# A change to a kernel

A Trainium2 kernel in Tile for eight cores. Each change is traced through the code before it is run; then its result is given, and at the end why.

## The inputs

From the reference program:

~~~python
D_MODEL = 1024
BATCH = 1
SEQ = 256
DEPTH = 2
MOBA_HEADS = 8
MOBA_HEAD_DIM = 64
MOBA_WIDTH = MOBA_HEADS * MOBA_HEAD_DIM
MOBA_BLOCK = 256
MOBA_TOPK = 3
ROPE_THETA = 10000.0
RET_HEADS = 4
RET_QK_DIM = 128
RET_V_DIM = 256
RET_QK_WIDTH = RET_HEADS * RET_QK_DIM
RET_V_WIDTH = RET_HEADS * RET_V_DIM
RET_CHUNK = 256
PEER_N_KEYS = 128
PEER_N_EXPERTS = PEER_N_KEYS * PEER_N_KEYS
PEER_HEADS = 8
PEER_KEY_DIM = 256
PEER_TOPK = 16
PEER_TOKEN_CHUNK = 128
DN_ALPHA = (2.0 * DEPTH) ** 0.25
DN_BETA = (8.0 * DEPTH) ** -0.25
LN_EPS = 1e-5
NEG = -1e30
IN_SIZES = (MOBA_WIDTH, MOBA_WIDTH, MOBA_WIDTH, RET_QK_WIDTH, RET_QK_WIDTH, RET_V_WIDTH, RET_V_WIDTH, D_MODEL, D_MODEL)
IN_WIDTH = sum(IN_SIZES)
SPLIT_POINTS = tuple(int(v) for v in np.cumsum(IN_SIZES)[:-1])
kernel_name = 'hybrid_moba_retnet_peer_deepnorm'
_drawn_inputs = setup_float32
def setup_float32(seed: int = 0) -> dict:
    key = jax.random.key(0)
    ks = jax.random.split(key, 14)
    f32 = jnp.float32
    offsets = np.concatenate([[0], np.cumsum(IN_SIZES)])
    col_scale = np.ones((IN_WIDTH,), np.float32)
    col_scale[offsets[2]:offsets[3]] = DN_BETA
    col_scale[offsets[5]:offsets[6]] = DN_BETA
    x = jax.random.normal(ks[0], (BATCH, SEQ, D_MODEL), f32)
    w_in = jax.random.normal(ks[1], (DEPTH, D_MODEL, IN_WIDTH), f32) * (D_MODEL ** -0.5) * jnp.asarray(col_scale)
    w_moba_out = jax.random.normal(ks[2], (DEPTH, MOBA_WIDTH, D_MODEL), f32) * (MOBA_WIDTH ** -0.5) * DN_BETA
    w_ret_out = jax.random.normal(ks[3], (DEPTH, RET_V_WIDTH, D_MODEL), f32) * (RET_V_WIDTH ** -0.5) * DN_BETA
    w_out = jax.random.normal(ks[4], (DEPTH, D_MODEL, D_MODEL), f32) * (D_MODEL ** -0.5) * DN_BETA
    ln1_g = 1.0 + 0.02 * jax.random.normal(ks[5], (DEPTH, D_MODEL), f32)
    ln1_b = 0.02 * jax.random.normal(ks[6], (DEPTH, D_MODEL), f32)
    peer_w_query = jax.random.normal(ks[7], (DEPTH, D_MODEL, PEER_HEADS * PEER_KEY_DIM), f32) * (D_MODEL ** -0.5)
    peer_sub_keys = jax.random.normal(ks[8], (DEPTH, 2, PEER_N_KEYS, PEER_KEY_DIM // 2), f32) * ((PEER_KEY_DIM // 2) ** -0.5)
    peer_u = jax.random.normal(ks[9], (DEPTH, PEER_N_EXPERTS, D_MODEL), f32) * (D_MODEL ** -0.5)
    peer_v = jax.random.normal(ks[10], (DEPTH, PEER_N_EXPERTS, D_MODEL), f32) * DN_BETA
    ln2_g = 1.0 + 0.02 * jax.random.normal(ks[11], (DEPTH, D_MODEL), f32)
    ln2_b = 0.02 * jax.random.normal(ks[12], (DEPTH, D_MODEL), f32)
    return {'x': x, 'w_in': w_in, 'w_moba_out': w_moba_out, 'w_ret_out': w_ret_out, 'w_out': w_out,
            'ln1_g': ln1_g, 'ln1_b': ln1_b, 'peer_w_query': peer_w_query, 'peer_sub_keys': peer_sub_keys,
            'peer_u': peer_u, 'peer_v': peer_v, 'ln2_g': ln2_g, 'ln2_b': ln2_b}
def setup_float32(seed=0):
    import zlib
    import numpy as np
    out = dict(_drawn_inputs(seed))
    spreads = {}
    factors = {}
    for name, (base, spread) in spreads.items():
        noise = np.random.default_rng([zlib.crc32(name.encode()), seed]).standard_normal(out[name].shape)
        drawn = base * np.exp(spread * noise) if base else spread * noise
        out[name] = __import__('jax').numpy.asarray(drawn.astype(out[name].dtype))
    for name, factor in factors.items():
        out[name] = (out[name] * factor).astype(out[name].dtype)
    return out
def setup_inputs():
    return {k: jnp.asarray(v).astype(jnp.bfloat16) for k, v in setup_float32(0).items()}
~~~

## The kernel

This version passes the check below. Parts that the changes do not touch are left out, as marked.

~~~python
import math
import numpy as np
import ml_dtypes
import concourse.bass as bass
from concourse import mybir
from concourse.kernels.custom_comms import mesh
BF = mybir.dt.bfloat16
F32 = mybir.dt.float32
U16 = mybir.dt.uint16
A = mybir.AluOpType
F = mybir.ActivationFunctionType
X = mybir.AxisListType.X
GROUPS = [list(range(8))]
DEPTH = 2
ALPHA = (2.0 * DEPTH) ** 0.25
EPS = 1e-5
I32 = mybir.dt.int32
CANDS = ((0, 2, 16), (2, 4, 8), (4, 8, 4), (8, 16, 1))
NC = sum((a1 - a0) * n for a0, a1, n in CANDS)
NEG = -1e30
C2 = 0.3755048
K1 = -1.25210483 / C2
K0 = 1.87660024 / C2
def input_shard_spec():
    every = ("core_a", "core_b", "hbm")
    return {"peer_u": (None, every, None), "peer_v": (None, every, None)}
def _tables():
# ... lines 28 to 42 left out
    code = [a * 16 + c for a0, a1, n in CANDS for a in range(a0, a1) for c in range(n)]
    ints = np.concatenate([np.arange(128), np.arange(128), np.array(code)]).astype(np.int32)
    small = np.concatenate([np.eye(128), mask, sel.sum(0)], axis=1).astype(b)
    return dict(rope=tab, decay=decay.reshape(4, 2, 128, 256).transpose(0, 2, 1, 3).reshape(4, 128, 512).astype(np.float32),
                sel=sel.astype(b), small=small, ints=np.tile(ints[None], (128, 1)))
def kernel(tc, ins, outs):
# ... lines 49 to 53 left out
    ET = mybir.EngineType
    with ExitStack() as es:
# ... lines 56 to 62 left out
        def mm():
            return pm.tile([128, 512], F32, name="mm")
        def ut():
            return pu.tile([128, 1024], BF, name="ut")
        small = cp.tile([128, 656], BF, name="small")
        ident, mask, selq = small[:, 0:128], small[:, 128:640], small[:, 640:656]
        onesb = cp.tile([128, 128], BF, name="onesb")
# ... lines 70 to 72 left out
        def after(dma, ins):
            tc.add_manual_dep(dma.ins, ins.ins.name, mybir.DependencyInfo(mybir.DependencyClass.Sync, mybir.DependencyReason.DATA), reason="pace")
        def paced(dma, cost=0.8, gate=None, window=2.5):
            if gate is not None:
                after(dma, gate)
            left = window - cost
            for old, c in reversed(recent):
                left -= c
                if left < 0:
                    after(dma, old)
                    break
            recent.append((dma, cost))
            return dma
        xin = [sp.tile([128, 1024], BF, name=f"xin{t}", tag=("P0", "P1")[t]) for t in range(2)]
        for t in range(2):
            nc.sync.dma_start(out=xin[t][:], in_=ins["x"][0].rearrange("(r h i) d -> h r i d", h=2, i=16)[t])
        W = [dict() for _ in range(DEPTH)]
        def load_mixer(l, load):
            w = W[l]
            wi = ins["w_in"][l]
            def cols(c0, n):
                return wi[:, bass.ds(c0, n)].rearrange("(c p) n -> p c n", p=128)
            a = wp.tile([128, 8, 384], BF, name="wA")
            w["A"] = a
# ... lines 97 to 100 left out
            b = wp.tile([128, 8, 448], BF, name="wB")
# ... lines 102 to 110 left out
        def load_g(l, load):
            wi = ins["w_in"][l]
            g = wp.tile([128, 8, 256], BF, name="wG")
            W[l]["G"] = g
            def cols(c0, n):
                return wi[:, bass.ds(c0, n)].rearrange("(c p) n -> p c n", p=128)
            load(nc.sync.dma_start(out=g[:, :, 0:128], in_=cols(4608 + pid * 128, 128)), 1.4)
            load(nc.sync.dma_start(out=g[:, :, 128:256], in_=cols(5632 + pid * 128, 128)), 1.4)
        def load_outs(l, load):
            w = W[l]
            ro = wp.tile([128, 8, 128], BF, name="wRO")
            w["RO"] = ro
            load(nc.sync.dma_start(out=ro[:], in_=ins["w_ret_out"][l][:, bass.ds(pid * 128, 128)].rearrange("(c p) n -> p c n", p=128)), 1.4)
            mo = wp.tile([128, 8, 128], BF, name="wMO")
            w["MO"] = mo
            for k in range(2):
                load(nc.sync.dma_start(out=mo[k * 64:(k + 1) * 64], in_=ins["w_moba_out"][l][:, bass.ds(pid * 128, 128)].rearrange("(c p) n -> p c n", p=64)))
            if l > 0:
                load_wo(l, load)
        def load_wo(l, load):
            wo = wp.tile([128, 1024], BF, name="wO")
            W[l]["O"] = wo
            load(nc.sync.dma_start(out=wo[:], in_=ins["w_out"][l][bass.ds(pid * 128, 128), :]))
        def load_q(l, gate=None):
            w = W[l]
            wq = wp.tile([128, 8, 256], BF, name="wQ")
            w["Q"] = wq
            for k in range(2):
                paced(nc.sync.dma_start(out=wq[:, 4 * k:4 * k + 4], in_=ins["peer_w_query"][l][k * 512:(k + 1) * 512, bass.ds(pid * 256, 256)].rearrange("(c p) n -> p c n", p=128)), gate=gate if k == 0 else None)
        def load_k(l, load):
            w = W[l]
            sk = wp.tile([128, 2, 128], BF, name="wK")
            w["K"] = sk
            load(nc.sync.dma_start(out=sk[:], in_=ins["peer_sub_keys"][l].rearrange("k p d -> p k d")))
        def load_u(l, k0, k1, gate=None):
            us = W[l].setdefault("U", [])
            for k in range(k0, k1):
                u = up.tile([128, 1024], BF, name="wU")
                us.append(u)
                paced(nc.sync.dma_start(out=u[:], in_=ins["peer_u"][l][k * 128:(k + 1) * 128]), gate=gate if k == k0 else None)
        def load_v(l, k0, k1, gate=None):
            if k0 == 0:
                W[l]["V"] = wp.tile([128, 16, 1024], BF, name="wV")
            for k in range(k0, k1):
                paced(nc.sync.dma_start(out=W[l]["V"][:, k], in_=ins["peer_v"][l][k * 128:(k + 1) * 128]), gate=gate if k == k0 else None)
        def gating(ins_):
            gates = [ins_]
            def load(dma, cost=0.8):
                return paced(dma, cost, gates.pop() if gates else None, 3.3)
            return load
        def free_load(dma, cost=0):
            return dma
        nc.scalar.dma_start(out=small[:, 0:128], in_=tabs["small"][:, 0:128])
        rope = cp.tile([128, 2, 288], F32, name="rope")
        sines = cp.tile([128, 2, 192], F32, name="sines")
        decay = cp.tile([128, 2, 256], F32, name="decay")
        nc.sync.dma_start(out=sines[:].rearrange("p t c -> p (t c)"), in_=tabs["rope"][:, :])
        load_mixer(0, free_load)
        lnrow = cp.tile([64, 128], BF, name="lnrow")
# ... lines 170 to 179 left out
        sel = cp.tile([128, 16], BF, name="sel")
        ints = cp.tile([128, 256 + NC], I32, name="ints")
        iotaj = cp.tile([128, 128, 4], BF, name="iotaj")
        nc.gpsimd.iota(iotaj[:], [[1, 128], [0, 4]], base=0, channel_multiplier=0, allow_small_or_imprecise_dtypes=True)
        iota16 = cp.tile([128, 16, 16], BF, name="iota16")
        nc.gpsimd.iota(iota16[:], [[1, 16], [0, 16]], base=0, channel_multiplier=0, allow_small_or_imprecise_dtypes=True)
        ones = cp.tile([128, 128], F32, name="ones")
        nc.vector.memset(ones[:], 1.0 / 1024.0)
        scrap = cp.tile([128, 2], F32, name="scrap")
        mhalf = cp.tile([128, 2], F32, name="mhalf")
        nc.vector.memset(mhalf[:], -0.5)
        nc.vector.memset(scrap[:, bass.ds(pv % 2, 1)], 0.0)
        def warm(n, rhs):
            ps = mm()
            for _ in range(n):
                nc.tensor.matmul(ps[:, 0:rhs.shape[-1]], ident, rhs, start=True, stop=True)
        mqk_ = cp.tile([128, 2, 256], BF, name="mqk")
        nc.gpsimd.memset(mqk_[64:128], 0.0)
        idle = cp.tile([128, 512], BF, name="idle")
# ... lines 199 to 202 left out
        xc = sp.tile([128, 8, 256], BF, name="xc", tag="ohi")
# ... lines 204 to 211 left out
        ln = cp.tile([128, 64], F32, name="ln")
        xs0 = sp.tile([128, 2, 8, 16], F32, name="xo")
        def late_setup():
            for h in range(2):
                nc.vector.tensor_copy(xs0[:, h], xc[:, :, bass.ds(h * 128 + pv * 16, 16)])
            ps = ut()
            nc.tensor.transpose(ps[:, 0:64], lnrow[:], ident[:64, :64])
            nc.vector.tensor_copy(ln[:], ps[:, 0:64])
            gains = ln[:].rearrange("p (n g) -> p n g", n=2)[:, :, 0:16]
            nc.vector.tensor_scalar(out=gains, in0=gains, scalar1=C2, scalar2=None, op0=A.mult)
        def lnpar(which, l):
            o = which * 16 + l * 8
            return ln[:, o:o + 8]
        def transpose_keys(l):
            ps = ut()
            for k in range(2):
                nc.tensor.transpose(ps[:, k * 128:(k + 1) * 128], W[l]["K"][:, k], ident)
            kt = wp.tile([128, 2, 128], BF, name="wKT")
            W[l]["KT"] = kt
            nc.scalar.copy(kt[:].rearrange("p k e -> p (k e)"), ps[:, 0:256])
        todo = []
        def fill(n, engines="a"):
            for k in range(n):
                if not todo:
                    return
                l, i = todo.pop(0)
                if i == 0:
                    W[l]["UT"] = wp.tile([128, 8, 16, 128], BF, name="wUT")
                ps = ut()
                for c in range(8):
                    nc.tensor.transpose(ps[:, c * 128:(c + 1) * 128], W[l]["U"][i][:, c * 128:(c + 1) * 128], ident)
                src = ps[:].rearrange("p (c e) -> p c e", c=8)
                (nc.vector.tensor_copy if engines[k % len(engines)] == "v" else nc.scalar.copy)(W[l]["UT"][:, :, i], src)
        def allgather(out, in_, pattern, stream):
            mesh.tile_mesh_allgather_device(tc, out, in_, pattern, replica_groups=GROUPS, stream=stream)
        def alltoall(out, in_, stream, pattern=None):
            mesh.tile_mesh_alltoall_device(tc, out, in_, pattern, replica_groups=GROUPS, stream=stream)
        def mixer(l, xt, xall, xs):
            w = W[l]
            vv = sp.tile([128, 2, 320], BF, name="vv")
            sg = sp.tile([128, 2, 128], F32, name="sg")
            t12s = [sp.tile([128, 2, 384], BF, name=f"t12_{t}", tag=f"P{t}") for t in range(2)]
            th = sp.tile([128, 2, 128], F32, name="th", tag="tky0")
            qkT = sp.tile([128, 2, 256], BF, name="qkT")
            mqk = mqk_
            sT = sp.tile([128, 2, 256], BF, name="sT")
            pay = sp.tile([128, 384], BF, name="pay")
            aps, bps = [None] * 2, [None] * 2
            def proj_a(t, o=0, n=384, c0=0, c1=8):
                if o == 0 and c0 == 0:
                    aps[t] = [mm()] * 3
                elif l > 0 and t == 1:
                    aps[t] = aps[t][0:o // 128] + [mm()] * 2
                ps = aps[t][o // 128]
                for c in range(c0, c1):
                    nc.tensor.matmul(ps[:, o:o + n], xt(t, c), w["A"][:, c, o:o + n], start=(c == 0), stop=(c == 7))
            def rope_halves(t):
                am = aps[t][2][:, 256:384].rearrange("p (h s j) -> p h s j", h=2, s=2)
                def halves(i):
                    return t12s[t][:, i, 256:384].rearrange("p (h s j) -> p h s j", h=2, s=2)
                nc.vector.tensor_tensor(out=halves(0), in0=am, in1=rope[:, t, 192:224].unsqueeze(1).unsqueeze(1).to_broadcast([128, 2, 2, 32]), op=A.mult)
                nc.vector.tensor_tensor(out=halves(1)[:, :, ::-1], in0=am,
                                        in1=rope[:, t, 224:288].rearrange("p (s j) -> p s j", s=2).unsqueeze(1).to_broadcast([128, 2, 2, 32]), op=A.mult)
            def rope_pairs(t, b0, b1):
                n = b1 - b0
                ar = aps[t][b0][:, b0 * 128:b1 * 128].rearrange("p (b j s) -> p b j s", b=n, s=2)
                def pairs(i):
                    return t12s[t][:, i, b0 * 128:b1 * 128].rearrange("p (b j s) -> p b j s", b=n, s=2)
                nc.vector.tensor_tensor(out=pairs(0), in0=ar, in1=rope[:, t, 0:64].unsqueeze(1).unsqueeze(3).to_broadcast([128, n, 64, 2]), op=A.mult)
                nc.vector.tensor_tensor(out=pairs(1)[:, :, :, ::-1], in0=ar,
                                        in1=rope[:, t, 64:192].rearrange("p (j s) -> p j s", s=2).unsqueeze(1).to_broadcast([128, n, 64, 2]), op=A.mult)
            def sum_moba(t):
                pm_ = mm()
                for b in range(2):
                    for i in range(2):
                        nc.tensor.matmul(pm_[0:64, b * 128:(b + 1) * 128], t12s[t][:, i, 256 + b * 64:320 + b * 64], ident, start=(i == 0), stop=(i == 1))
                nc.scalar.copy(mqk[0:64, :, t * 128:(t + 1) * 128], pm_[0:64, 0:256].rearrange("p (b r) -> p b r", b=2))
            def sum_ret(t):
                pr = mm()
                for b in range(2):
                    for i in range(2):
                        nc.tensor.matmul(pr[:, b * 128:(b + 1) * 128], t12s[t][:, i, b * 128:(b + 1) * 128], ident, start=(i == 0), stop=(i == 1))
                nc.vector.tensor_copy(qkT[:, :, t * 128:(t + 1) * 128], pr[:, 0:256].rearrange("p (b r) -> p b r", b=2))
            def proj_b(t, o=0, n=448, c0=0, c1=8):
                if o == 0 and c0 == 0:
                    bps[t] = mm()
                for c in range(c0, c1):
                    nc.tensor.matmul(bps[t][:, o:o + n], xt(t, c), w["B"][:, c, o:o + n], start=(c == 0), stop=(c == 7))
            def values(t):
                nc.scalar.copy(vv[:, t], bps[t][:, 0:320])
            def silu_a(t):
                nc.scalar.activation(th[:, t], bps[t][:, 320:448], F.Tanh, scale=0.5)
            def silu_b(t):
                nc.vector.scalar_tensor_tensor(out=sg[:, t], in0=th[:, t], scalar=1.0, in1=bps[t][:, 320:448], op0=A.add, op1=A.mult)
            mS, mp, mz, mdg, mpt, mpT = ([None] * 2 for _ in range(6))
            def scores(t):
                mS[t] = S = mm()
                nc.tensor.matmul(S[:, 0:256], mqk[:, 0, t * 128:(t + 1) * 128], mqk[:, 1, :], start=True, stop=False)
                nc.tensor.matmul(S[:, 0:256], ident, mask[:, t * 256:(t + 1) * 256], start=False, stop=True)
            def expo(t):
                n = 256
                nm = sp.tile([128, 1], F32, name=f"nm{t}")
                nc.vector.tensor_reduce(out=nm[:], in_=mS[t][:, 0:n], axis=X, op=A.max, negate=True)
                mp[t] = sp.tile([128, 256], BF, name=f"p{t}")
                mz[t] = sp.tile([128, 1], F32, name=f"z{t}")
                nc.scalar.activation(mp[t][:, 0:n], mS[t][:, 0:n], F.Exp, bias=nm[:], accum_out=mz[t][:])
            rzs = [None] * 2
            def inverse(t):
                rzs[t] = sp.tile([128, 1], F32, name=f"rz{t}")
                nc.vector.reciprocal(rzs[t][:], mz[t][:])
            def diag(t):
                mdg[t] = sp.tile([128, 128], BF, name=f"dg{t}")
                nc.scalar.activation(mdg[t][:], ident, F.Copy, scale=rzs[t][:])
            def probs(t):
                mpt[t] = pt = mm()
                for k in range(2):
                    nc.tensor.matmul(pt[:, k * 128:(k + 1) * 128], mp[t][:, k * 128:(k + 1) * 128], mdg[t][:], start=True, stop=True)
                mpT[t] = sp.tile([128, 256], BF, name=f"pT{t}")
                nc.scalar.copy(mpT[t][:], pt[:, 0:256])
            def attend(t, py):
                for k in range(2):
                    nc.tensor.matmul(py[0:64, t * 128:(t + 1) * 128], vv[:, k, 256:320], mpT[t][:, k * 128:(k + 1) * 128], start=(k == 0), stop=(k == 1))
                nc.scalar.copy(pay[t * 64:(t + 1) * 64, 256:384], py[0:64, t * 128:(t + 1) * 128])
            def ret_scores():
                sps = mm()
                for m in range(2):
                    nc.tensor.matmul(sps[:, m * 256:(m + 1) * 256], qkT[:, 1, m * 128:(m + 1) * 128], qkT[:, 0, :], start=True, stop=True)
                return sps
            def ret_decay(sps):
                sv = sps[:].rearrange("p (m c) -> p m c", m=2)
                for t in range(2):
                    cs = slice(t * 128, (t + 1) * 128)
                    nc.vector.tensor_tensor(out=sT[:, :, cs], in0=sv[:, :, cs], in1=decay[:, :, cs], op=A.mult)
            mv = sp.tile([128, 2, 2], F32, name="mv")
            yps = [None] * 2
            def ret_y(t):
                yps[t] = yp = mm()
                for m in range(2):
                    nc.tensor.matmul(yp[:, 0:256], sT[:, m, t * 128:(t + 1) * 128], vv[:, m, 0:256], start=(m == 0), stop=(m == 1))
            sts = [None] * 2
            def ret_bn(t):
                sts[t] = sp.tile([128, 6], F32, name=f"st{t}")
                nc.vector.bn_stats(sts[t][:], yps[t][:, 0:256])
            rs = sp.tile([128, 2], F32, name="rs")
            def ret_rs():
                for t in range(2):
                    nc.vector.bn_aggr(mv[:, t], sts[t][:])
                ve = sp.tile([128, 2], F32, name="ve")
                nc.vector.tensor_scalar(out=ve[:], in0=mv[:, :, 1], scalar1=EPS, scalar2=None, op0=A.add)
                nc.gpsimd.tensor_tensor(out=rs[:], in0=ve[:], in1=mhalf[:], op=A.pow)
            def ret_norm():
                yr0s = []
                for t in range(2):
                    yr0 = sp.tile([128, 128], F32, name=f"yr0{t}")
                    yr0s.append(yr0)
                    nc.vector.scalar_tensor_tensor(out=yr0[:], in0=yps[t][:, bass.ds((pv % 2) * 128, 128)], scalar=mv[:, t, 0:1], in1=sg[:, t], op0=A.subtract, op1=A.mult)
                psT = ut()
                for t in range(2):
                    yr = sp.tile([128, 128], BF, name=f"yr{t}")
                    nc.vector.tensor_scalar(out=yr[:], in0=yr0s[t][:], scalar1=rs[:, t:t + 1], scalar2=0.5, op0=A.mult, op1=A.mult)
                    nc.tensor.transpose(psT[:, t * 128:(t + 1) * 128], yr[:], ident)
                return nc.vector.tensor_copy(pay[:, 0:256], psT[:, 0:256])
            gp = [None]
            def gate(b, c0=0, c1=8):
                if b == 0 and c0 == 0:
                    gp[0] = mm()
                last = None
                for c in range(c0, c1):
                    last = nc.tensor.matmul(gp[0][:, b * 256:(b + 1) * 256], w["G"][:, c, b * 128:(b + 1) * 128], xall(c), start=(c == 0), stop=(c == 7))
                return last
            if l == 0:
                for b in range(2):
                    for t in range(2):
                        proj_a(t, b * 128, 128)
                        rope_pairs(t, b, b + 1)
                    warm(9, ident)
                for t in range(2):
                    proj_a(t, 256, 128)
                    rope_halves(t)
                for t in range(2):
                    sum_ret(t)
                for t in range(2):
                    sum_moba(t)
                proj_b(0, 0, 320)
                values(0)
                sps = ret_scores()
                proj_b(1, 0, 320)
                values(1)
                ret_decay(sps)
                scores(0)
                scores(1)
                expo(0)
                expo(1)
                ret_y(0)
                ret_y(1)
                proj_b(0, 320, 128)
                silu_a(0)
                proj_b(1, 320, 128)
                gate(0, 0, 2)
                ret_bn(0)
                inverse(0)
                diag(0)
                silu_a(1)
                ret_bn(1)
                inverse(1)
                diag(1)
                ret_rs()
                silu_b(0)
                silu_b(1)
                probs(0)
                probs(1)
                gate(0, 2, 4)
            else:
                proj_a(0, c1=6)
                yield
                proj_a(0, c0=6)
                rope_pairs(0, 0, 2)
                yield
                sum_ret(0)
                proj_b(0)
                yield
                rope_halves(0)
                sum_moba(0)
                values(0)
                silu_a(0)
                proj_a(1, 0, 128)
                rope_pairs(1, 0, 1)
                proj_a(1, 128, 128)
                rope_pairs(1, 1, 2)
                silu_b(0)
                proj_a(1, 256, 128)
                sum_ret(1)
                rope_halves(1)
                proj_b(1, 0, 320, c1=4)
                sps = ret_scores()
                sum_moba(1)
                proj_b(1, 0, 320, c0=4)
                scores(0)
                scores(1)
                values(1)
                ret_decay(sps)
                expo(0)
                expo(1)
                ret_y(0)
                ret_y(1)
                proj_b(1, 320, 128)
                gate(0, 0, 4)
                silu_a(1)
                ret_bn(0)
                inverse(0)
                diag(0)
                ret_bn(1)
                inverse(1)
                diag(1)
                ret_rs()
                silu_b(1)
                probs(0)
                probs(1)
            attend(0, mm())
            attend(1, mm())
            sent = ret_norm()
            ag = sp.tile([128, 8, 384], BF, name="agy", tag="G")
            allgather(ag[:], pay[:], "R p f -> S p R f", "a")
            if l == 0:
                paced(nc.sync.dma_start(out=sel[:], in_=tabs["sel"][bass.ds(pid, 1)].rearrange("o p c -> p (o c)")), 0.1, sent)
                load_wo(0, paced)
                load_u(0, 0, 4)
            else:
                load_u(l, 9, 12, sent)
                load_q(l)
            if l > 0:
                fill(1, "v")
            gate(0, 4, 8)
            gate(1)
            if l == 0:
                late_setup()
            transpose_keys(l)
            xa = sp.tile([128, 2, 8, 16], F32, name="xa")
            nc.vector.tensor_scalar(out=xa[:], in0=xs[:], scalar1=ALPHA, scalar2=None, op0=A.mult)
            if l == 0:
                warm(5, small[:, 128:640])
            tg = sp.tile([128, 512], F32, name="tg", tag="wsend")
            nc.scalar.activation(tg[:], gp[0][:], F.Tanh, scale=0.5)
            if l > 0:
                fill(2, "av")
            ba = [mm(), mm()]
            for R in range(8):
                for t in range(2):
                    nc.tensor.matmul(ba[t][:, 0:128], w["MO"][t * 64:(t + 1) * 64, R], ag[t * 64:(t + 1) * 64, R, 256:384], start=(R == 0), stop=(R == 7))
            br = [mm(), mm()]
            for t in range(2):
                for R in range(8):
                    nc.tensor.matmul(br[t][:, 0:128], w["RO"][:, R], ag[:, R, t * 128:(t + 1) * 128], start=(R == 0), stop=(R == 7))
            g12 = sp.tile([128, 512], F32, name="g12", tag="wrecv0")
            g1, g2 = g12[:, 0:256], g12[:, 256:512]
            mg = sp.tile([128, 2, 8, 16], BF, name="mg")
            for t in range(2):
                cs = slice(t * 128, (t + 1) * 128)
                nc.vector.scalar_tensor_tensor(out=g1[:, cs], in0=tg[:, cs], scalar=1.0, in1=ba[t][:, 0:128], op0=A.add, op1=A.mult)
            for t in range(2):
                cs = slice(t * 128, (t + 1) * 128)
                nc.vector.scalar_tensor_tensor(out=g2[:, cs], in0=tg[:, 256 + t * 128:384 + t * 128], scalar=1.0, in1=br[t][:, 0:128], op0=A.add, op1=A.mult)
                nc.vector.tensor_tensor(out=mg[:, t].rearrange("p r i -> p (r i)"), in0=g1[:, cs], in1=g2[:, cs], op=A.add)
            ms = sp.tile([128, 2, 1024], BF, name="ms", tag="wsend")
            mr = sp.tile([128, 2, 1024], BF, name="mr", tag="wrecv1")
            for p in range(2):
                for n0, n1, copy in (((0, 512, nc.scalar.copy), (512, 1024, nc.vector.tensor_copy)),
                                     ((0, 512, nc.scalar.copy), (512, 768, nc.vector.tensor_copy), (768, 1024, nc.scalar.copy)))[p]:
                    op = mm()
                    nc.tensor.matmul(op[:, 0:n1 - n0], mg[:, p].rearrange("p r i -> p (r i)"), w["O"][:, n0:n1], start=True, stop=True)
                    got = copy(ms[:, p, n0:n1], op[:, 0:n1 - n0])
                alltoall(mr[:, p], ms[:, p], "bc"[p], "R (S q) n -> S (R q) n")
            if l == 0:
                load_u(0, 4, 9, got)
                load_q(0)
                load_u(0, 9, 10)
            else:
                load_u(l, 12, 16, got)
            fill(3, "vaa") if l else fill(4, "va")
            zt = sp.tile([128, 2, 8, 16], F32, name="zt")
            def fetch(p):
                mx = mm()
                for c in range(8):
                    got = nc.tensor.matmul(mx[:, c * 16:c * 16 + 16], mr[:, p, c * 128:(c + 1) * 128], selq, start=True, stop=True)
                nc.vector.scalar_tensor_tensor(out=zt[:, p].rearrange("p c i -> p (c i)"), in0=mx[:, 0:128], scalar=0.5, in1=xa[:, p].rearrange("p c i -> p (c i)"), op0=A.mult, op1=A.add)
                return got
            yield zt, fetch
        def layernorm(z, H, gi, bi, l, x, hi, tag, between, fetch=None):
            n = 16 * H
            def bi_(a):
                return a.unsqueeze(2).to_broadcast([128, H, 8, 16])
            def bc_(a):
                return a.unsqueeze(1).unsqueeze(3).to_broadcast([128, H, 8, 16])
            sq = sp.tile([128, H, 8, 16], BF, name="lnsq" + tag)
            part = sp.tile([128, H, 16], F32, name="lnpart" + tag)
            for h in range(H):
                got = fetch(h) if fetch else None
                nc.scalar.activation(sq[:, h], z[:, h], F.Square)
                nc.vector.tensor_reduce(out=part[:, h], in_=z[:, h].rearrange("p c i -> p i c"), axis=X, op=A.add)
            if H == 2:
                nc.scalar.activation(scrap[:], mhalf[:], F.Gelu_apprx_tanh)
            yield
            sps = mm()
            m = sps[:, 0:n].rearrange("p (h i) -> p h i", h=H)
            e2 = sps[:, 32:32 + n].rearrange("p (h i) -> p h i", h=H)
            nc.tensor.matmul(sps[:, 0:n], ones[:], part[:].rearrange("p h i -> p (h i)"), start=True, stop=True)
            for c in range(8):
                nc.tensor.matmul(sps[:, 32:32 + n], onesb, sq[:, :, c, :], start=(c == 0), stop=(c == 7))
            v = sp.tile([128, H, 16], F32, name="lnv" + tag)
            y = sp.tile([128, H, 16], F32, name="lny" + tag)
            a = sp.tile([128, H, 16], F32, name="lna" + tag)
            d = sp.tile([128, H, 8, 16], F32, name="lnd" + tag)
            nc.vector.tensor_copy(a[:], m)
            nc.vector.tensor_tensor(out=y[:], in0=a[:], in1=a[:], op=A.mult)
            nc.vector.tensor_tensor(out=d[:], in0=z, in1=bi_(a[:]), op=A.subtract)
            nc.vector.scalar_tensor_tensor(out=v[:], in0=e2, scalar=EPS, in1=y[:], op0=A.add, op1=A.subtract)
            nc.vector.tensor_scalar(out=y[:].bitcast(I32), in0=v[:].bitcast(I32), scalar1=-0.5, scalar2=float(0x5f3759df), op0=A.mult, op1=A.add)
            nc.vector.tensor_tensor(out=a[:], in0=y[:], in1=y[:], op=A.mult)
            nc.vector.tensor_tensor(out=a[:], in0=a[:], in1=v[:], op=A.mult)
            nc.gpsimd.tensor_tensor(out=d[:], in0=d[:], in1=bc_(lnpar(gi, l)), op=A.mult)
            nc.vector.scalar_tensor_tensor(out=a[:], in0=a[:], scalar=K1, in1=a[:], op0=A.add, op1=A.mult)
            nc.vector.scalar_tensor_tensor(out=y[:], in0=a[:], scalar=K0, in1=y[:], op0=A.add, op1=A.mult)
            nc.vector.tensor_tensor(out=d[:], in0=d[:], in1=bi_(y[:]), op=A.mult)
            nc.vector.tensor_tensor(out=hi, in0=d[:], in1=bc_(lnpar(bi, l)), op=A.add)
            yield
            between()
            yield nc.vector.tensor_tensor(out=x, in0=d[:], in1=bc_(lnpar(bi, l)), op=A.add)
        def topk(l, p, Ss, pays):
            ky = sp.tile([128, 256], F32, name=f"tky{p}")
            k2 = sp.tile([128, 2, 128], F32, name=f"tk2{p}")
            v = sp.tile([128, 2, 16], F32, name=f"tv{p}")
            nc.vector.scalar_tensor_tensor(out=ky[:].bitcast(I32), in0=Ss[p][:, 0:256].bitcast(I32), scalar=-128, in1=ints[:, 0:256], op0=A.bitwise_and, op1=A.bitwise_or)
            yield
# ... lines 585 to 592 left out
            cd = sp.tile([128, NC], F32, name=f"tcd{p}")
# ... lines 594 to 601 left out
            ixi = sp.tile([128, 2, 16], I32, name=f"tixi{p}")
            fin = sp.tile([128, 16], F32, name=f"tfin{p}")
            c2 = sp.tile([128, NC], F32, name=f"tc2{p}")
            nc.vector.max(fin[:, 0:8], cd[:])
            nf = sp.tile([128, 1], F32, name=f"tnf{p}")
            nc.vector.tensor_scalar(out=ixi[:].rearrange("p s k -> p (s k)"), in0=v[:].rearrange("p s k -> p (s k)").bitcast(I32), scalar1=127, scalar2=None, op0=A.bitwise_and)
            ixb = sp.tile([128, 2, 16], BF, name=f"tixb{p}")
# ... lines 609 to 612 left out
            ixr = sp.tile([128, 2, 16, 16], BF, name=f"tixr{p}")
# ... lines 614 to 617 left out
            abi = sp.tile([128, 2, 16], I32, name=f"tabi{p}")
            nc.vector.tensor_scalar(out=abi[:, 0], in0=fin[:].bitcast(I32), scalar1=4, scalar2=15, op0=A.logical_shift_right, op1=A.bitwise_and)
            nc.vector.tensor_scalar(out=abi[:, 1], in0=fin[:].bitcast(I32), scalar1=15, scalar2=None, op0=A.bitwise_and)
            ab = sp.tile([128, 2, 16], BF, name=f"tab{p}")
            ex = sp.tile([128, 16], F32, name=f"tex{p}")
            zs = sp.tile([128, 1], F32, name=f"tzs{p}")
            ta = sp.tile([128, 16], F32, name=f"tta{p}")
            nc.scalar.activation(ta[:], fin[:], F.Tanh, bias=nf[:], scale=0.5)
            yield
            nc.vector.tensor_copy(ab[:], abi[:])
            yield
            pay = sp.tile([128, 16, 3], BF, name=f"tpay{p}")
            eq = sp.tile([128, 2, 16, 16], BF, name=f"teq{p}")
            nc.vector.tensor_tensor(out=eq[:], in0=ab[:].unsqueeze(2).to_broadcast([128, 2, 16, 16]),
                                    in1=iota16[:].unsqueeze(1).to_broadcast([128, 2, 16, 16]), op=A.is_equal)
            yield
            nc.vector.tensor_tensor(out=eq[:], in0=eq[:], in1=ixr[:], op=A.mult)
            nc.vector.tensor_scalar(out=ex[:], in0=ta[:], scalar1=-1.0, scalar2=1.0, op0=A.mult, op1=A.add)
            yield
            nc.vector.reciprocal(ex[:], ex[:])
            rz = sp.tile([128, 1], F32, name=f"trz{p}")
            nc.vector.scalar_tensor_tensor(out=ex[:], in0=ta[:], scalar=1.0, in1=ex[:], op0=A.add, op1=A.mult, accum_out=zs[:])
            with nc.allow_low_precision("integers below 128 are exact in bf16"):
                nc.vector.tensor_reduce(out=pay[:, :, 0:2].rearrange("p k s -> p s k"), in_=eq[:].rearrange("p s a k -> p s k a"), axis=X, op=A.add)
            nc.vector.reciprocal(rz[:], zs[:])
            got = nc.vector.tensor_scalar(out=pay[:, :, 2], in0=ex[:], scalar1=rz[:], scalar2=None, op0=A.mult)
            ai = sp.tile([128, 8, 16, 3], BF, name=f"tai{p}")
            allgather(ai[:].rearrange("p h k s -> p h (k s)"), pay[:].rearrange("p k s -> p (k s)"), "R p f -> S p R f", "bd"[p])
            pays[p] = ai
            if p == 1 and l + 1 < DEPTH:
                load_mixer(l + 1, gating(got))
            yield
        def peer(l, zt, finish, following=None):
            w = W[l]
            zt, fetch = zt
            x = sp.tile([128, 2, 8, 16], F32, name="xs")
            hi = sp.tile([128, 2, 8, 16], BF, name="xhi")
            lo = sp.tile([128, 2, 8, 16], BF, name="xlo")
            xh = sp.tile([128, 8, 2, 8, 16], BF, name="xh")
            xl = sp.tile([128, 8, 2, 8, 16], BF, name="xl", tag="P0")
            def send(out, in_, stream):
                allgather(out[:].rearrange("p r h c i -> p r (h c i)"), in_[:].rearrange("p h c i -> p (h c i)"), "R p f -> S p R f", stream)
            norm = layernorm(zt[:], 2, 0, 1, l, x[:], hi[:], "a", lambda: send(xh, hi, "a"), fetch)
            next(norm)
            warm(2, small[:, 128:640])
            next(norm)
            fill(2)
            warm(1, small[:, 128:640])
            fill(2)
            warm(1, small[:, 128:640])
            fill(1)
            next(norm)
            lo_ = nc.vector.tensor_tensor(out=lo[:], in0=x[:], in1=hi[:], op=A.subtract)
            send(xl, lo, "c")
            if l == 0:
                paced(nc.sync.dma_start(out=ints[:], in_=tabs["ints"][:, :]), 0.5, lo_)
                load_u(0, 10, 16)
                load_v(0, 0, 16)
            xa = sp.tile([128, 2, 8, 16], F32, name="xa")
            nc.vector.tensor_scalar(out=xa[:], in0=x[:], scalar1=ALPHA, scalar2=None, op0=A.mult)
            warm(2, hi[:].rearrange("p h c i -> p (h c i)"))
            fill(1, "v")
            qh = sp.tile([128, 2, 2, 128], BF, name="qh")
            ql = sp.tile([128, 2, 2, 128], BF, name="ql")
            qps = [[mm(), mm()] for _ in range(2)]
            G = sp.tile([128, 16, 256], BF, name="G")
            def query(p, k, src, first):
                for c in range(8):
                    ins_ = nc.tensor.matmul(qps[p][k][:, 0:128], w["Q"][:, c, k * 128:(k + 1) * 128], src[:, :, p, c, :],
                                            start=(first and c == 0), stop=(not first and c == 7))
                return ins_
            def split_hi(p, k):
                nc.scalar.copy(qh[:, k, p], qps[p][k][:, 0:128])
            def split_lo(p, k):
                nc.vector.tensor_tensor(out=ql[:, k, p], in0=qps[p][k][:, 0:128], in1=qh[:, k, p], op=A.subtract)
            def search(p):
                S = mm()
                for k in range(2):
                    for i, src in enumerate((qh, ql)):
                        nc.tensor.matmul(S[:, k * 128:(k + 1) * 128], src[:, k, p], w["KT"][:, k], start=(i == 0), stop=(i == 1))
                return S
            hps = [None]
            pend = []
            def flush():
                while pend:
                    i, hp = pend.pop(0)
                    nc.scalar.activation(G[:, i - 1:i + 1].rearrange("p a l -> p (a l)"), hp[:], F.Gelu_apprx_tanh)
            def hidden(i):
                if i % 2 == 0:
                    hps[0] = mm()
                hp = hps[0]
                o = (i % 2) * 256
                for c in range(8):
                    nc.tensor.matmul(hp[:, o:o + 256], w["UT"][:, c, i], xh[:, :, :, c, :], start=(c == 0), stop=(c == 7))
                if i % 2 == 1:
                    pend.append((i, hp))
            query(0, 0, xh, True)
            query(0, 1, xh, True)
            ins_ = query(1, 0, xh, True)
            if l > 0:
                load_v(l, 0, 8, ins_)
            for k in range(2):
                query(0, k, xl, False)
                split_hi(0, k)
                split_lo(0, k)
            query(1, 1, xh, True)
            Ss = [search(0), None]
            query(1, 0, xl, False)
            query(1, 1, xl, False)
            pays = [None, None]
            tops = [topk(l, p, Ss, pays) for p in range(2)]
            def steps(g, n):
                for _ in range(n):
                    if next(g, 0) == 0:
                        return False
                return True
            for k in range(2):
                split_hi(1, k)
            hidden(0)
            if l == 0:
                fill(1)
            steps(tops[0], 4)
            split_lo(1, 0)
            hidden(1)
            flush()
            steps(tops[0], 3)
            split_lo(1, 1)
            early = 7 if l else 6
            for i in range(2, early):
                if l == 0 and i > 2:
                    fill(1)
                steps(tops[0], 99)
                hidden(i)
                if i == 2:
                    Ss[1] = search(1)
                if i >= 5:
                    flush()
            steps(tops[1], 2)
            wrs = [None] * 2
            def spread(p):
                ai = pays[p]
                kp = mm()
                for s in range(3):
                    nc.tensor.matmul(kp[:, s * 16:(s + 1) * 16], ai[:, :, :, s].rearrange("p h k -> p (h k)"), sel[:], start=True, stop=True)
                ijg = sp.tile([128, 3, 16], BF, name=f"ijg{p}")
                got = nc.vector.tensor_copy(ijg[:].rearrange("p s q -> p (s q)"), kp[:, 0:48])
                if l > 0 and p == 0:
                    load_v(l, 8, 12, got)
                ohj = sp.tile([128, 4, 128, 4], BF, name="ohj")
                ohi = sp.tile([128, 4, 128, 4], BF, name="ohi")
                ws = sp.tile([128, 128, 16], BF, name="wsend")
                def onehots(b):
                    def bq(s):
                        return ijg[:, s, 4 * b:4 * b + 4].unsqueeze(1).to_broadcast([128, 128, 4])
                    nc.vector.tensor_tensor(out=ohi[:, b], in0=iotaj[:], in1=bq(0), op=A.is_equal)
                    nc.vector.tensor_tensor(out=ohj[:, b], in0=iotaj[:], in1=bq(1), op=A.is_equal)
                    nc.vector.tensor_tensor(out=ohi[:, b], in0=ohi[:, b], in1=bq(2), op=A.mult)
                def product(b):
                    wpz = mm()
                    for q in range(4):
                        nc.tensor.matmul(wpz[:, q * 128:(q + 1) * 128], ohj[:, b, :, q], ohi[:, b, :, q], start=True, stop=True)
                    got = nc.scalar.copy(ws[:, :, 4 * b:4 * b + 4].rearrange("p i q -> p q i"), wpz[:].rearrange("p (q i) -> p q i", q=4))
                    if b == 3:
                        wr = sp.tile([128, 8, 16, 16], BF, name=f"wrecv{p}")
                        alltoall(wr[:].rearrange("p r i q -> p r (i q)"), ws[:].rearrange("p (s i) q -> p s (i q)", s=8), "ac"[p])
                        wrs[p] = wr
                        if p == 0 and l > 0:
                            load_v(l, 12, 16, got)
                        if p == 1 and l + 1 < DEPTH:
                            load_g(l + 1, gating(got))
                            load_u(l + 1, 0, 6)
                            todo.extend((l + 1, i) for i in range(16))
                return onehots, product
            onehots, product = spread(0)
            onehots(0)
            hidden(early)
            if l == 0:
                fill(1)
            else:
                onehots(1)
                hidden(early + 1)
            product(0)
            flush()
            for b in range(1, 4):
                if l == 0 or b > 1:
                    onehots(b)
                if b < 3:
                    hidden(early + b + (l > 0))
                    if l == 0 and b == 1:
                        fill(1)
                product(b)
                if b != 2:
# ... lines 810 to 813 left out
            xo = sp.tile([128, 2, 8, 16], F32, name="xo")
            hio = sp.tile([128, 2, 16, 8], BF, name="hio")
            rc2 = sp.tile([128, 2, 1024], BF, name="rc", tag="xh")
            Ps = []
            def gated(p, k0=0, k1=4):
                if k0 == 0:
                    Ps.append(sp.tile([128, 16, 128], BF, name=f"P{p}"))
                P = Ps[p]
                for i4 in range(k0, k1):
                    sl = slice(i4 * 4, i4 * 4 + 4)
                    nc.vector.tensor_tensor(out=P[:, sl].rearrange("p i (r q) -> p i r q", r=8), in0=gv[:, sl, :, p, :],
                                            in1=wrs[p][:, :, sl, :].rearrange("p r i q -> p i r q"), op=A.mult)
            for i in range(done, 16):
                hidden(i)
                if l == 0 and i == 13:
                    flush()
                    gated(0, 0, 2)
                    onehots, product = spread(1)
                    onehots(0)
                if l == 0 and i == 14:
                    gated(0, 2, 3)
                    onehots(1)
            if l == 0:
                product(0)
                onehots(2)
            flush()
            gated(0, 3 if l == 0 else 0, 4)
            if l == 0:
                onehots(3)
            def reduce_(p):
                rc = rc2[:, p]
                fp = mm()
                for c in range(8):
                    first = nc.tensor.matmul(fp[:, c * 16:c * 16 + 16], rc[:, c * 128:(c + 1) * 128], selq, start=True, stop=True)
                zp = sp.tile([128, 1, 8, 16], F32, name=f"zp{p}")
                nc.vector.tensor_tensor(out=zp[:, 0].rearrange("p c i -> p (c i)"), in0=fp[:, 0:128], in1=xa[:, p].rearrange("p c i -> p (c i)"), op=A.add)
                norm = layernorm(zp[:], 1, 2, 3, l, xo[:, p:p + 1], hio[:, p:p + 1].rearrange("p h i c -> p h c i"), f"b{p}", lambda: finish(p, hio))
                next(norm)
                yield first
                yield from norm
            ob2 = sp.tile([128, 2, 1024], BF, name="ob")
            spots = {(0, 10): 0, (0, 13): 1, (1, 0): 2, (1, 3): 3} if l else {(0, 2): 1, (0, 6): 2, (0, 10): 3}
            red = None
            for p in range(2):
                if p == 1:
                    gated(1)
                    if l + 1 < DEPTH:
                        nc.scalar.activation(scrap[:], mhalf[:], F.Exp)
                ob = ob2[:, p]
                for n, (n0, n1) in enumerate((((0, 512), (512, 1024)), ((0, 512), (512, 768), (768, 1024)))[p]):
                    op = mm()
                    for i in range(16):
                        if p == 0 and l > 0 and (n, i) == (0, 4):
                            onehots, product = spread(1)
                            onehots(0)
                        if p == 0 and (n, i) in spots:
                            b = spots[n, i]
                            if l > 0 and b < 3:
                                onehots(b + 1)
                            product(b)
                        if p == 1 and (n, i) == (0, 11):
                            red = reduce_(0)
                            next(red)
                        if p == 1 and (n, i) == (1, 0):
                            next(red)
                        if l == 0 and p == 1 and (n, i) == (2, 8):
                            next(red)
                        nc.tensor.matmul(op[:, 0:n1 - n0], Ps[p][:, i], w["V"][:, i, n0:n1], start=(i == 0), stop=(i == 15))
                    nc.scalar.copy(ob[:, n0:n1], op[:, 0:n1 - n0])
                    if p == 1:
                        alltoall(rc2[:, p, n0:n1], ob[:, n0:n1], "bdb"[n], "R (S q) n -> S (R q) n")
                if p == 0:
                    alltoall(rc2[:, p], ob, "d", "R (S q) n -> S (R q) n")
            mix = None
            if l + 1 < DEPTH:
                mix = following(xo)
                next(mix)
                red = reduce_(1)
                next(red)
                next(mix)
                fill(1)
                next(red)
                next(mix)
                fill(3, "ava")
                gate = next(red)
            else:
                next(red)
                red = reduce_(1)
                next(red)
                warm(2, small[:, 128:640])
                next(red)
                warm(6, small[:, 128:640])
                gate = next(red)
            if mix:
                load_u(l + 1, 6, 9, gate)
                load = gating(None)
                load_k(l + 1, load)
                load_outs(l + 1, load)
            return mix
        xgs, fos = [], []
        fas = []
        def next_x(p, hio):
            if p == 0:
                xgs.append(sp.tile([128, 2, 128, 8], BF, name="xg", tag="ohj"))
            xg = xgs[0][:, p]
            allgather(xg.rearrange("p (r i) c -> p r (i c)", r=8), hio[:, p].rearrange("p i c -> p (i c)"), "R p f -> S p R f", "ac"[p])
        def output(p, hio):
            if p == 0:
                fas.append(wp.tile([16, 2, 8, 1024], BF, name="fa", tag="wUT"))
                fos.append(sp.tile([16, 2, 1024], BF, name="fo", tag="ohi"))
            fo, fa = fos[0][:, p], fas[0]
            for k in range(2):
                f = ut()
                for c in range(4):
                    nc.tensor.transpose(f[0:16, c * 128:(c + 1) * 128], hio[:, p, :, 4 * k + c], ident)
                (nc.scalar.copy if k == 0 else nc.vector.tensor_copy)(fo[:, k * 512:(k + 1) * 512], f[0:16, 0:512])
            allgather(fa[:, p], fo, "R p f -> S p R f", "ac"[p])
            nc.sync.dma_start(out=outs[0][0].rearrange("(r h i) d -> h i r d", h=2, i=16)[p], in_=fa[:, p])
        todo.extend((0, i) for i in range(16))
        def later(xo):
            return mixer(1, lambda t, c: xgs[0][:, t, :, c], lambda c: xgs[0][:, :, :, c], xo)
        mix = mixer(0, lambda t, c: xc[:, c, t * 128:(t + 1) * 128], lambda c: xc[:, c, :], xs0)
        mix = peer(0, next(mix), next_x, later)
        peer(1, next(mix), output)
~~~

## The check

Each version is built for the chip and then run in the instruction-level simulator with its race detector on. The run must end, and the outputs must be finite and agree with the reference within bounds. A version can fail by a data race, a semaphore race, a deadlock, NaN or inf, wrong values, a read of memory that it has not written, or a refusal by the build. The simulator fills memory that was never written with NaN and refuses most reads of bytes that still belong to an earlier tile. Tile gives a tile its slot at its first write; tiles of one tag take their slots in the order in which the code first writes them, while other ready work may be reordered; a deadlock over slots is found when the kernel is built. The race detector takes semaphore waits and drains, with what follows from them, as order. Queue order serves between TensorE's matmuls and transposes, except in the row-tile case below; on another engine it does not order a compute instruction's write after an earlier compute instruction's read, whatever the distance. It also counts as data races, when nothing orders them, two engines on one PSUM bank and 32-partition quadrant, reads included; two matmuls from different row tiles of one tiling mode into one bank and quadrant; and two Pool instructions in which different Q7 cores both read or both write the same 16 partitions, the cores being counted from each operand's start partition. A wait on an engine's compute instruction covers its earlier compute instructions. Most reads of SBUF or PSUM bytes last written under another tensor's name are refused, padding included.

## Change 1, to the kernel above

~~~diff
--- before.py
+++ after.py
@@ -422,20 +422,20 @@
                 probs(1)
                 gate(0, 2, 4)
             else:
-                proj_a(0, c1=6)
+                proj_a(0, c1=4)
                 yield
-                proj_a(0, c0=6)
+                proj_a(0, c0=4)
                 rope_pairs(0, 0, 2)
                 yield
                 sum_ret(0)
                 proj_b(0)
                 yield
                 rope_halves(0)
-                sum_moba(0)
                 values(0)
                 silu_a(0)
                 proj_a(1, 0, 128)
                 rope_pairs(1, 0, 1)
+                sum_moba(0)
                 proj_a(1, 128, 128)
                 rope_pairs(1, 1, 2)
                 silu_b(0)
@@ -524,10 +524,9 @@
             if l == 0:
                 load_u(0, 4, 9, got)
                 load_q(0)
-                load_u(0, 9, 10)
             else:
                 load_u(l, 12, 16, got)
-            fill(3, "vaa") if l else fill(4, "va")
+            fill(3, "vaa")
             zt = sp.tile([128, 2, 8, 16], F32, name="zt")
             def fetch(p):
                 mx = mm()
@@ -671,7 +670,7 @@
             send(xl, lo, "c")
             if l == 0:
                 paced(nc.sync.dma_start(out=ints[:], in_=tabs["ints"][:, :]), 0.5, lo_)
-                load_u(0, 10, 16)
+                load_u(0, 9, 16)
                 load_v(0, 0, 16)
             xa = sp.tile([128, 2, 8, 16], F32, name="xa")
             nc.vector.tensor_scalar(out=xa[:], in0=x[:], scalar1=ALPHA, scalar2=None, op0=A.mult)
@@ -744,7 +743,7 @@
             split_lo(1, 1)
             early = 7 if l else 6
             for i in range(2, early):
-                if l == 0 and i > 2:
+                if l == 0:
                     fill(1)
                 steps(tops[0], 99)
                 hidden(i)
@@ -887,11 +886,11 @@
             mix = None
             if l + 1 < DEPTH:
                 mix = following(xo)
+                fill(1)
                 next(mix)
                 red = reduce_(1)
                 next(red)
                 next(mix)
-                fill(1)
                 next(red)
                 next(mix)
                 fill(3, "ava")
~~~

### Trace

1. Hunks in order.
   - (a) Layer 1 `proj_a(0)` is cut at c=4 instead of c=6, and `sum_moba(0)` moves behind `rope_pairs(1, 0, 1)`. This touches the `mm` ring, `t12s[0]` (tag P0) and `mqk`.
   - (b) `load_u(0, 9, 10)` leaves the mixer, and layer 0's `fill(4, "va")` becomes `fill(3, "vaa")`. This touches tags wU and wUT and the `ut` ring.
   - (c) `load_u(0, 10, 16)` becomes `load_u(0, 9, 16)`.
   - (d) Layer 0 also fills at i=2.
   - (e) At the end of `peer(0)`, `fill(1)` moves ahead of the first `next(mix)`.

2. Cut at 4. The first call runs c=0..3 with `start=(c == 0)`, the second c=4..7 with `stop=(c == 7)`. `o == 0 and c0 == 0` is false on the second call, so `aps[0]` stays one bank. Between the calls `reduce_(1)` takes another `mm` tile for `fp`. Could its `start=True` clear the group's bits? The Trainium skill's PSUM page confines the clear to the output's own bank, and two live tiles never share one. The sum is unchanged.

3. Moved `sum_moba(0)`. It reads `t12s[0][:, i, 256:384]`, written in full by `rope_halves(0)`, which still precedes it. Its output goes to `mqk[0:64, :, 0:128]`, first read in layer 1 by `scores(0)`, much later. The operands and the 64 output partitions are as before.

4. Ring order of `mm` from layer 1's start: M1 aps0, M2 `fp`, M3 layernorm `sps`, M4 `sum_ret(0)`, M5 bps0, M6 aps1 first bank, M7 `pm_`, M8 and M9 the other aps1 banks, M10 `sum_ret(1)`, M11 bps1. Only M6 and M7 swap. The pool's count is in lines left out. Can a cycle form? With six slots, M7 can have M1's at the latest, freed by `rope_halves(0)`, and M11 can have M5's at the latest, freed by `silu_b(0)`; both come earlier in the code. With five, M6 can have M1's at the latest and M10 can have M5's, again freed earlier. Four query banks plus S[0] are live together, so five is the least possible. No cycle.

5. Fill counts, layer 0. `load_u(0, 0, 4)` and `load_u(0, 4, 9)` put U0..U8 in the list before peer.
   - Mixer `fill(3)` takes 0, 1, 2; the layernorm fills 2+2+1 take 3..7. Index 7 is below 9, so the list lookup succeeds.
   - `load_u(0, 9, 16)` then appends 9..15, and `fill(1, "v")` takes 8.
   - After `hidden(0)`, one fill takes 9.
   - The loop i=2,3,4,5 takes 10, 11, 12, 13.
   - After `hidden(6)` one takes 14; the b==1 fill takes 15.

   The old sequence also ended with 14 and 15 there.

6. Reads of UT. `hidden(0)` follows fill 8 and `hidden(1)` follows fill 9. `hidden(2)` follows fill 10, `hidden(5)` fill 13, and `hidden(7)` comes before fill 15 but needs only index 7. Every block is written under the name wUT before its matmuls.

7. Slots of wU and the sync queue. U9 now stands behind `load_q(0)` and the ints DMA, which is gated on `lo_`. Does `lo_` need U9? The VectorE work before it includes fill copies of indices up to 7 only, and those need U0..U7. Fill 9 needs U9, and U9 needs `lo_`: one direction. For N slots, U15 waits for fill 15−N. Even at N=4 that is fill 11, before `hidden(3)`. What PE does up to there needs xh, xl, Q and KT; `topk` p=0 needs ints; all are issued before U15, and none needs V. No cycle.

8. Pacing. `paced` adds edges only from a DMA to older entries in `recent`, or to an older gate. For ints, left is 2.0; entries of 0.8 give 1.2, 0.4, −0.4, so it waits on the third-last, now U8. The other two are `load_q`'s halves. Every edge points backwards.

9. The early `fill(1)`. It pops (1, 0) and creates layer 1's wUT. `todo.extend` and `load_u(l + 1, 0, 6)` ran in `product(3)` of p=1, so U[0] exists. The old wUT's last readers, `hidden(15)` and earlier, are issued on PE before. Its DMA follows `load_g`, whose wG slot was freed by layer 0's gate matmuls. Nothing on that path needs `mix`. Then `fill(3, "ava")` takes 1..3, below six. Layer 1's later fills 1+2+3+5+1 complete 16.

10. Collectives keep their streams and call order. No tile is added, so space does not grow. Matmul values are identical.

11. Forecast: a pass. The riskiest access is fill's read of `W[l]["U"][i]` after the ninth load was withdrawn; it is closed by `fill(3, "vaa")`, which keeps the highest index before `load_u(0, 9, 16)` at 7. The residual doubt is the left-out pool sizes.

Verdict before the run: it passes the check (chance of passing: 91 in 100).

### Result

The version passed the check.

## Why change 1 passed

A near version read memory that it had not written, or went out of bounds:

~~~text
concourse.bass_interp.WorkerFailure: Worker process crashed during simulation: 1 (exit code 1), 2 (exit code 1), 3 (exit code 1), 4 (exit code 1), 5 (exit code 1), 6 (exit code 1), 7 (exit code 1), 8 (exit code 1)
Worker 1 raised RuntimeError: Attempt to read data for sbuf tensor wUT_1523 (id: 176) accessed memory that's potentially conflicting with
- wUT_593 (line 239, id: 80)
(The other workers' errors are in this exception's `raised`, and on stderr.)
~~~

From that version to this one:

~~~diff
--- before.py
+++ after.py
@@ -432,9 +432,9 @@
                 yield
                 rope_halves(0)
-                sum_moba(0)
                 values(0)
                 silu_a(0)
                 proj_a(1, 0, 128)
                 rope_pairs(1, 0, 1)
+                sum_moba(0)
                 proj_a(1, 128, 128)
                 rope_pairs(1, 1, 2)
@@ -894,5 +894,5 @@
                 next(red)
                 next(mix)
-                fill(2)
+                fill(3, "ava")
                 gate = next(red)
             else:
~~~

The place that could most easily break is the budget of transposes into layer 1's `wUT`. Each `fill` step pops one entry of `todo` and writes one block `W[l]["UT"][:, :, i]`. Layer 1 must make 16 such steps, because `hidden(i)` reads blocks 0 to 15, and in `peer` no printed fill after `fill(1, "v")` runs in `peer(1, ...)`: the remaining ones stand under conditions with `l == 0` or under `if l + 1 < DEPTH`.

The change moves `fill(1)` ahead of the first `next(mix)` but keeps it, and `fill(3, "ava")` stays. The count is 1+3 at the end of `peer(0)`, 1+2+3 in the mixer, 2+2+1 in the layernorm and 1 after it: 16.

The near version has `fill(2)` instead of `fill(3, "ava")`. Its total is 15, so block 15 is never written under the new name. The message reports a read of `wUT_1523` that conflicts with `wUT_593`, likely layer 1's tile over layer 0's bytes; the reader is likely `hidden(15)`. The rule, a refusal to read bytes that still belong to an earlier tile, comes from the check's statement and the message. The other difference, the place of `sum_moba(0)`, writes no `wUT` block.

Layer 0's count also stays 16: 3+5+1+1+4+1+1, the fill added at i=2 replacing the one dropped from `fill(4, "va")`.

On a chip. No chip run of this version is shown, and a pass in the simulator leaves that open.

The trace in hindsight. Step 9 decided it: "Layer 1's later fills 1+2+3+5+1 complete 16" is the count that the near version misses by one. Step 5 closes layer 0.

Step 4 is false in "so five is the least possible": the first write of S[0] could wait for `split_lo(0, 0)`, which makes the last read of the first `qps[0]` bank and does not need S[0]. Five does not follow from layer 0's mixer either: in code order two `bps`, two `yps` and `gp` are open before `silu_b`, but the first write of `gp` could wait for `silu_b(0)`, which does not need it.

Step 7 is false in "fill copies of indices up to 7 only" for VectorE: before `lo_` only index 0, from `fill(3, "vaa")`, is copied there; the rest go to ScalarE.

Step 11 named layer 0's U loads as riskiest, not layer 1's total. It also credits `fill(3, "vaa")` with too much: with `fill(4, "va")` the highest index before `load_u(0, 9, 16)` would be 8, still in the list, and the withdrawn load, index 9, was the tenth. Steps 4 and 7 rested on left-out pool sizes; the build settles those slot doubts.

To carry over. When fill calls that drain a shared work list are moved or resized, add up the calls per layer and compare with the blocks that the later matmuls read, counting only the calls that the layer's conditions let run.
